# A change to a kernel

A Trainium2 kernel in raw Bass for eight cores. Each change is traced through the code before it is run; then its result is given, and at the end why.

## The inputs

From the reference program:

~~~python
D_MODEL = 1024
BATCH = 1
SEQ = 128
DEPTH = 2
DEC_BATCH = 1
DEC_SEQ = 512
PAST_LEN = 256
GRID_W = 64
HEAD_DIM = 64
RET_HEADS = 4
RWKV_HEADS = 8
MLSTM_HEADS = 4
RET_W = RET_HEADS * HEAD_DIM
RWKV_W = RWKV_HEADS * HEAD_DIM
MLSTM_W = MLSTM_HEADS * HEAD_DIM
MIX_W = RET_W + RWKV_W + MLSTM_W
RWKV_DECAY_RANK = 64
RWKV_A_RANK = 64
RWKV_GATE_RANK = 128
MLSTM_GATES = 2 * 2 * MLSTM_HEADS
RET_IN = 4 * RET_W
RWKV_IN = 3 * RWKV_W + RWKV_DECAY_RANK + RWKV_A_RANK + RWKV_GATE_RANK
MLSTM_IN = 4 * MLSTM_W + MLSTM_GATES
IN_COLS = RET_IN + RWKV_IN + MLSTM_IN
CHUNK = 128
ROPE_BASE = 10000.0
PEER_HEADS = 8
PEER_NKEYS = 128
PEER_EXPERTS = PEER_NKEYS * PEER_NKEYS
PEER_QDIM = 256
PEER_HALF = PEER_QDIM // 2
PEER_TOPK = 16
PEER_BLOCK = 128
DEEPNORM_ALPHA = (2 * DEPTH) ** 0.25
DEEPNORM_BETA = (8 * DEPTH) ** -0.25
LN_EPS = 1e-5
kernel_name = 'hybrid_ret_rwkv7_mlstm_peer_dit_step'
~~~

The reference program's inputs, by name, type and shape, before any split over the cores:

~~~text
x_prompt: float32 [1, 128, 1024]
x_sample: float32 [1, 512, 1024]
c: float32 [1, 1024]
state_ret: float32 [1, 2, 2, 4, 64, 64]
state_rwkv: float32 [1, 2, 2, 8, 64, 64]
state_mlstm_c: float32 [1, 2, 2, 4, 64, 64]
state_mlstm_n: float32 [1, 2, 2, 4, 64]
state_mlstm_m: float32 [1, 2, 2, 4]
c_ctx: float32 [1024]
w_mod: float32 [2, 1024, 6144]
b_mod: float32 [2, 6144]
w_in: float32 [2, 1024, 3856]
w_out: float32 [2, 1024, 1024]
ret_decay: float32 [2, 2, 4]
ret_gn: float32 [2, 2, 256]
rwkv_mu: float32 [2, 1792]
rwkv_w0: float32 [2, 2, 512]
rwkv_w_up: float32 [2, 2, 64, 512]
rwkv_a0: float32 [2, 2, 512]
rwkv_a_up: float32 [2, 2, 64, 512]
rwkv_g_up: float32 [2, 128, 512]
rwkv_kk: float32 [2, 512]
rwkv_ka: float32 [2, 512]
rwkv_rk: float32 [2, 512]
rwkv_gn: float32 [2, 2, 512]
mlstm_conv: float32 [2, 3, 512]
mlstm_gate_bias: float32 [2, 2, 2, 4]
mlstm_gn: float32 [2, 2, 256]
ln1: float32 [2, 2, 1024]
ln2: float32 [2, 2, 1024]
peer_wq: float32 [2, 1024, 2048]
peer_keys: float32 [2, 8, 2, 128, 128]
peer_u: float32 [2, 16384, 1024]
peer_v: float32 [2, 16384, 1024]
~~~

## The kernel

This version passes the check below. Parts that the changes do not touch are left out, as marked.

~~~python
from contextlib import ExitStack
import concourse.bass as bass
from concourse import mybir
P = 128
D_MODEL = 1024
KC = D_MODEL // P
NT = 4
TOK = NT * P
CORES = 8
LAT_CORES = 6
PRE_CORES = CORES - LAT_CORES
OWN_TILES = NT // 2
HALF_CORES = LAT_CORES // 2
HALF = OWN_TILES * P
LAT_ROWS = -(-HALF // HALF_CORES)
PRE_ROWS = P // PRE_CORES
OWN = 88
DEPTH = 2
# ... lines 19 to 23 left out
EXPERTS = P * P
# ... lines 25 to 31 left out
DENSE = NT - 1
TD = DENSE * P
NBATCH = TD // NB
GRP = 4
NGRP = P // GRP
NPRM = 46
AHEAD = GRP - 1
HID = GRP - 1
EXP_AFTER = (9, 17, 26)
# ... lines 41 to 50 stand in the diff
U32 = mybir.dt.uint32
F32R = mybir.dt.float32r
ALU = mybir.AluOpType
ACT = mybir.ActivationFunctionType
AX = mybir.AxisListType.X
ds = bass.ds
def tile(nc, ctx, name, shape, dt=F32):
    return ctx.enter_context(nc.sbuf_tensor(f"{name}_{nc.next_id()}", shape, dt))
class Chain:
    def __init__(self, eng, sem, before=0):
        self.eng, self.sem, self.before, self.n = eng, sem, before, 0
    def inc(self, ins):
        self.n += 1
        ins.then_inc(self.sem, 1)
    def sync(self):
        self.eng.wait_ge(self.sem, self.before + self.n)
    def __call__(self, ins):
        self.inc(ins)
        self.sync()
class Phase:
# ... lines 71 to 79 left out
    def sb(self, name, shape, dt=F32):
        return tile(self.nc, self.ctx, name, shape, dt)
# ... lines 82 to 96 left out
            def _(sp):
                for to, given in loads:
                    sp.dma_start(to, given).then_inc(ph.sem("loaded"), 16)
                sp.wait_ge(ph.sem("loaded"), 16 * len(loads))
        ph.meet()
def build(nc, D):
    with ExitStack() as ctx:
        def sb(name, shape, dt=F32):
            return tile(nc, ctx, name, shape, dt)
        PS = ctx.enter_context(nc.psum_tensor("PS", [P, 8, 512], F32))
        ident = sb("ident", [P, P])
# ... lines 108 to 116 left out
        row_loaded = [ctx.enter_context(nc.semaphore(f"row{b}_loaded")) for b in range(BUFS_DENSE + BUFS_OWN)]
# ... lines 118 to 120 left out
        for layer in range(DEPTH):
            last = layer == DEPTH - 1
            src = X if layer else D["x"]
            with ExitStack() as mixer:
                def mb(name, shape, dt=F32):
                    return tile(nc, mixer, name, shape, dt)
                B = {"chan": mb("chan", [P, CT, COLS]),
# ... lines 128 to 130 left out
                    hh, hl = tile(nc, part, "h_hi", [P, KC, TOK], F32R), tile(nc, part, "h_lo", [P, KC, TOK], F32R)
# ... lines 132 to 137 left out
                B["Y"] = mb("Y", [P, NT, D_MODEL])
# ... lines 139 to 146 left out
            with ExitStack() as ex:
                def eb(name, shape, dt=F32):
                    return tile(nc, ex, name, shape, dt)
                if last:
                    hrow = eb("hrow", [P, D_MODEL])
                    picks = eb("picks", [P, 3, P])
                    with nc.sbuf_tensor("h3T", [P, KC, P], F32) as h3T:
                        normalise(nc, XOWN, h3T, modT, 16, PS, ident, 1)
# ... lines 155 to 161 stand in the diff
                    picks = eb("picks", [P, 3, P])
                    hh, hl = eb("hh", [P, KC, TOK], F32R), eb("hl", [P, KC, TOK], F32R)
                    with nc.sbuf_tensor("h2T", [P, KC, TOK], F32) as h2T:
                        normalise(nc, X, h2T, modT, 16, PS, ident, NT, hh, hl)
                        token_rows(nc, h2T, DENSE, hrow, PS, ident)
                    with nc.sbuf_tensor("slots", [P, 3, TD], F32) as slots:
                        route(nc, D, layer, hh, hl, PS, ident, NT, picks, slots)
                    ffn = eb("ffn", [P, NT, D_MODEL])
                    experts(nc, D, layer, hh, hl, ffn, hrow, picks, row_loaded[:BUFS_DENSE], PS)
                    finish(nc, D, layer, ffn, X, X, grow, PS, ones, NT, (modT, scond, ident))
MOD_W = 2 * D_MODEL
# ... lines 173 to 181 left out
        mm = pe.matmul(PS[0:1, bank + c, :], scond[:, n % KC, :], wm[:, n % 3, c * 512:(c + 1) * 512], start=(n % KC == 0), stop=False)
# ... lines 183 to 200 left out
        mm = pe.transpose(PS[:, 4, j:j + 1], M["mrow"][:, j * P:(j + 1) * P], ident[0:1, 0:1])
# ... lines 202 to 206 left out
def keep_columns(dve, S, cols, modT, first):
# ... lines 208 to 210 left out
    scale = modT[:, first + 8:first + 16]
    dve.tensor_scalar(scale, scale, 1.0, None, ALU.add).then_inc(S("mod_ready"), 1)
    dve.wait_ge(S("mod_ready"), 2)
def normalise(nc, X, hT, modT, first, PS, ident, nt, hi=None, lo=None, columns=None):
    with Phase(nc, "x_loaded stats_ready var_ready root_ready inv_ready norm_ready turned cols_act cols_dve hi_ready lo_ready " + ("cond_loaded silu_ready " + MOD_COLUMNS if columns else "")) as ph:
        S = ph.sem
# ... lines 217 to 226 left out
        def turned(t, k):
# ... lines 228 to 231 left out
        with nc.Block() as block:
            @block.sync
            def _(sp):
                if columns:
                    sp.dma_start(cond[:], D["cond"]).then_inc(S("cond_loaded"), 16)
                    load_columns(sp, S, D, 0, M)
                else:
                    load_rows(sp)
            @block.vector
            def _(dve):
# ... lines 242 to 253 left out
                def norm(t):
                    if t >= 2:
                        dve.wait_ge(S("turned"), t - 1)
                    dve.tensor_scalar(xn[:, t % 2, :], x[:, t, :], mv[:, t, 0:1], rs[:, 1, t:t + 1], ALU.subtract, ALU.mult).then_inc(S("norm_ready"), 1)
# ... lines 258 to 280 left out
            def _(act):
# ... lines 282 to 287 left out
                for t in range(nt):
                    act.wait_ge(S("turned"), t + 1)
                    for k in range(HALF_K):
                        act.activation(hT[:, k, cols(t)], turned(t, k), ACT.Identity,
                                       scale=modT[:, first + 8 + k:first + 9 + k], bias=modT[:, first + k:first + k + 1]).then_inc(S("cols_act"), 1)
# ... lines 293 to 298 left out
            def _(pe):
                if columns:
                    pe.wait_ge(S("silu_ready"), 1)
                    make_columns(pe, S, PS, scond, ident, ones, M)
                    pe.wait_ge(S("mod_ready"), 2)
                for t in range(nt):
                    pe.wait_ge(S("norm_ready"), t + 1)
                    for k in range(KC):
                        mm = pe.transpose(turned(t, k), xn[:, t % 2, k * P:(k + 1) * P], ident[:])
                    mm.then_inc(S("turned"), 1)
        ph.meet()
def project_in(nc, D, layer, hh, hl, B, edge, PS):
    chan, tokm, prm = B["chan"], B["tokm"], B["prm"]
    NCH, TW = len(TOKEN_PARTS), max(w for _, w, _ in TOKEN_PARTS)
    own = layer == DEPTH - 1
# ... lines 314 to 322 left out
    with Phase(nc, "prm_loaded pads_zero wa_loaded wb_loaded ta_loaded tb_loaded hi_ready split acc_ready acc_read tacc_ready tacc_read edge_cut") as ph:
        S = ph.sem
# ... lines 325 to 330 left out
        with nc.Block() as block:
# ... lines 332 to 398 left out
            def _(dve):
# ... lines 400 to 409 left out
                second = chan[:, :, P + 1:P + 2]
# ... lines 411 to 414 left out
def prepare(nc, D, layer, B, modT, scond, grow, PS, ident, ones):
    chan, tokm, prm, kkn, gates = B["chan"], B["tokm"], B["prm"], B["kkn"], B["gates"]
    with Phase(nc, "c_loaded shifted conv_ready silu_done low_done key_ready square_ready sums_ready root_ready z_ready ln_ready "
                   "bias_loaded w0_loaded w1_loaded w2_loaded w_used rows_ready rows_kept cols_ready mod_ready dve_step act_step") as ph:
        S = ph.sem
# ... lines 420 to 435 left out
        with nc.Block() as block:
            @block.sync
            def _(sp):
                for to, given in loads:
                    sp.dma_start(to, given).then_inc(S("c_loaded"), 16)
                sp.dma_start(bmod[:], D["b_mod"][layer][0:1, MOD_W:3 * MOD_W]).then_inc(S("bias_loaded"), 16)
                load_mod(sp, S, D, layer, wm, (1, 2))
# ... lines 443 to 486 left out
            def _(act):
# ... lines 488 to 496 left out
                for part in range(2):
                    act.wait_ge(S("rows_ready"), part + 1)
                    rows = PS[0:1, 4 * part:4 * part + 4, :].rearrange("p b n -> p (b n)")
# ... lines 500 to 527 left out
def rwkv(nc, D, layer, B, keep, PS, ident, ones):
    with ExitStack() as ctx:
        W = {n: tile(nc, ctx, "r_" + n, s) for n, s in {
            "tri": [P, 2, 257],
            "strict": [P, 2, P], "near": [P, 2, P],
            "incl": [P, 2, P], "strictT": [P, 2, P],
            "lvl": [P, 4, P],
            "lora": [P, 2, 512],
# ... lines 536 to 546 left out
        with Phase(nc, "loaded zeroed") as ph:
            with nc.Block() as block:
                @block.sync
                def _(sp):
                    for to, given in loads:
                        sp.dma_start(to, given).then_inc(ph.sem("loaded"), 16)
                    sp.wait_ge(ph.sem("loaded"), 16 * len(loads))
                @block.gpsimd
                def _(pool):
                    zeroed = [B["Y"], B["rwkv_hist"], B["la_hist"], B["m_hist"]]
                    for part in zeroed:
                        pool.memset(part[:], 0.0).then_inc(ph.sem("zeroed"), 1)
                    pool.wait_ge(ph.sem("zeroed"), len(zeroed))
# ... lines 560 to 568 left out
def rwkv_tiles(nc, B, W, PS, ident, ones, keep, slots):
# ... lines 570 to 576 left out
    with Phase(nc, "dve_step " + " ".join(f"{n}{d}" for n in names.split() for d in range(2))) as ph:
        def S(name, d):
            return ph.sem(f"{name}{d}")
# ... lines 580 to 585 left out
        with nc.Block() as block:
            @block.scalar
            def _(act):
                def minus_rhs(half, d):
                    act.wait_ge(S("rh_ready", d), half + 1)
                    act.activation(W["L"][d][:, 0:2, :].rearrange("p j (x n) -> p x j n", x=2), parity(d, 0, HD), ACT.Copy,
                                   scale=-1.0).then_inc(S("rhn_ready", d), 1)
# ... lines 593 to 650 left out
            def _(dve):
                ch = Chain(dve, ph.sem("dve_step"))
                def start_state(d, js):
                    kept = keep[:, ds(steps[d], 1), way[d]]
# ... lines 655 to 679 left out
                for half in range(2):
                    for d in range(2):
                        E, G = W["E"][d], W["G"][d]
# ... lines 683 to 688 left out
                    for d in range(2):
                        L, E, ET = W["L"][d], W["E"][d], W["ET"][d]
# ... lines 691 to 736 left out
            def _(pool):
                for half in range(2):
                    for k, out in enumerate(("E", "ET", "E")):
                        for d in range(2):
                            last = (S("pow_ready", d), 3 * half + 3), (S("zp_ready", d), 3 * half + 3), (S("merge_ready", d), 6 * half + 1)
                            pool.wait_ge(*last[k])
                            pool.tensor_tensor(W[out][d][:], W["L"][d][:], bc(W["lvl"][:, k + 1, :], 1, 4), ALU.mult).then_inc(S("lm_ready", d), 1)
            @block.tensor
            def _(pe):
# ... lines 746 to 760 left out
                def step_out(half, d):
                    KR, G, s0, vt, L = (W[n][d] for n in ("KR", "G", "s0", "vt", "L"))
# ... lines 763 to 804 left out
                for half in range(2):
# ... lines 806 to 822 left out
                    for k in range(4):
                        for d in range(2):
                            E, ET, Z = (W[n][d] for n in ("E", "ET", "Z"))
# ... lines 826 to 877 left out
        def sb(name, shape, dt=F32):
            return tile(nc, ctx, name, shape, dt)
        W = {n: sb("l_" + n, s) for n, s in {
            "cum": [P, 2, P], "negm": [P, 2, P], "dist": [P, 2, P], "pos": [P, 2, 3],
            "rdec": [P, 8], "wret": [P, 2, 4, P], "fret": [P, 2, 3, 4],
            "state": [P, 2, 4, HD + 1],
            "m": [P, 2, 4]}.items()}
# ... lines 885 to 898 left out
                def _(pool):
                    for d in range(2):
                        pool.memset(W["va"][d][:], 1.0).then_inc(S("zeroed"), 1)
                    pool.wait_ge(S("zeroed"), 2)
                @block.sync
                def _(sp):
                    for to, given in loads:
                        sp.dma_start(to, given).then_inc(S("loaded"), 16)
                    sp.wait_ge(S("loaded"), 16 * len(loads))
                @block.scalar
                def _(act):
                    act.wait_ge(S("loaded"), 16 * len(loads))
                    act.activation(W["rdec"][:], W["rdec"][:], ACT.Exp).then_inc(S("lg_ready"), 1)
                    act.wait_ge(S("dist_ready"), 1)
                    act.activation(W["wret"][:], W["wret"][:], ACT.Exp).then_inc(S("w_ready"), 1)
                    act.activation(W["fret"][:], W["fret"][:], ACT.Exp).then_inc(S("w_ready"), 1)
                    act.wait_ge(S("w_ready"), 2)
# ... lines 916 to 950 left out
        S = ph.sem
        with nc.Block() as block:
            @block.gpsimd
            def _(pool):
                for d in dirs:
                    for i, c0 in enumerate((512, ML_V)):
                        pool.tensor_copy(W["va"][d][:, 4 * i:4 * i + 4, 0:HD], tokm[:, ds(tiles[d], 1), c0:c0 + 256].rearrange("p a (h n) -> p (a h) n", h=4)).then_inc(S("v_ready"), 1)
# ... lines 958 to 996 left out
                    dve.tensor_tensor(diag[:], bc(ident[:], 1, 4), bc(c[:], 2, P), ALU.mult).then_inc(S("diag_ready"), 1)
# ... lines 998 to 1096 left out
def mix_out(nc, D, layer, B, src, dst, grow, PS, ident, ones, sel=None, own_idx=None, own_loaded=None):
# ... lines 1098 to 1100 left out
    own = sel is not None
    nt = OWN_TILES if own else NT
    outs, ys = (1, nt) if own else (nt, 2)
    with Phase(nc, SEMS) as ph:
        S = ph.sem
        W = {n: ph.sb("m_" + n, s) for n, s in {
            "wo": [P, KC, D_MODEL], "gup": [P, 512], "gn": [P, 2, D_MODEL], "ln": [P, 2, D_MODEL], "hsel": [P, 2],
            "gb": [P, D_MODEL], "x": [P, D_MODEL], "y": [P, ys, D_MODEL], "sq": [P, D_MODEL], "T": [P, KC, P],
            "rk": [P, 4, P], "sil": [P, 256], "og": [P, 256], "bon": [P, 8],
            "mean": [P, 16], "var": [P, 2, 16], "st": [P, 2, 6], "mv": [P, 2, 4]}.items()}
# ... lines 1111 to 1113 left out
        with nc.Block() as block:
# ... lines 1115 to 1158 left out
            def _(act):
# ... lines 1160 to 1173 left out
                def second(t):
# ... lines 1175 to 1187 left out
            def _(pe):
# ... lines 1189 to 1199 left out
                def turn(t):
# ... lines 1201 to 1203 left out
                    for k in range(KC):
                        turned, cols = PS[:, 6 + k // 4, (k % 4) * P:(k % 4 + 1) * P], slice(k * P, (k + 1) * P)
# ... lines 1206 to 1236 left out
            def _(dve):
# ... lines 1238 to 1265 left out
                def second(t):
# ... lines 1267 to 1292 left out
def route(nc, D, layer, hh, hl, PS, ident, nt, picks, slots=None):
    with ExitStack() as ctx:
        iota = tile(nc, ctx, "iota", [P, P])
        with ExitStack() as c2:
# ... lines 1297 to 1301 left out
            with Phase(nc, "e_ready exp_ready slots_ready slots_kept turned dve_step u0_loaded u1_loaded uhi_ready u_split h_ready gelu_ready "
                           "ahead0_stored ahead1_stored ahead2_stored ahead3_stored") as ph:
                K = {n: ph.sb("k_" + n, s, dt) for n, s, dt in (
# ... lines 1305 to 1315 left out
def queries_own(nc, D, layer, hT, scores, iota, PS):
    BUFS = 4
    with Phase(nc, "k_loaded acc_ready q_ready s_ready s_read " + " ".join(f"w{b}_loaded" for b in range(BUFS))) as ph:
        S = ph.sem
# ... lines 1320 to 1324 left out
            def _(sp):
                for g in range(16):
                    if g >= BUFS:
                        sp.wait_ge(S("acc_ready"), g - BUFS + 1)
                    sp.dma_start(wt[:, g % BUFS], D["wq"][layer, g]).then_inc(S(f"w{g % BUFS}_loaded"), 16)
                    if g == 0:
                        sp.dma_start(keys[:], D["keys"][layer]).then_inc(S("k_loaded"), 16)
                        sp.dma_start(iota[:], D["c_iota"]).then_inc(S("k_loaded"), 16)
# ... lines 1333 to 1369 left out
        S = ph.sem
# ... lines 1371 to 1377 left out
            def _(sp):
                sp.dma_start(keys[:], D["keys"][layer]).then_inc(S("k_loaded"), 16)
                sp.dma_start(iota[:], D["c_iota"]).then_inc(S("k_loaded"), 16)
                for i in range(0, 8):
                    for b in range(2):
                        sp.wait_ge(S("split"), i * 2 + b + 1)
                        sp.dma_start(wt[:, b], D["wq"][layer, i * 2 + b]).then_inc(S(WL[b]), 16)
# ... lines 1385 to 1415 left out
            def _(pool):
                pool.sem_inc(S("split"), 2)
                for i in range(0, 8):
                    for b in range(2):
                        pool.wait_ge(S("hi_ready"), i * 2 + b + 1)
                        pool.tensor_tensor(wl[:, b], wt[:, b], wh[:, b].bitcast(F32), ALU.subtract).then_inc(S("split"), 1)
            @block.scalar
            def _(act):
                for i in range(0, 8):
                    for b in range(2):
                        act.wait_ge(S(WL[b]), i * 16 + 16)
                        act.wait_ge(S("acc_ready"), i * 2 + b + 1)
                        act.activation(wh[:, b], wt[:, b], ACT.Copy).then_inc(S("hi_ready"), 1)
# ... lines 1429 to 1450 left out
def top_pairs(nc, D, ph, K, scores, slots, picks, iota, PS, ident, nt, ahead):
    S = ph.sem
    NEG = -3.0e38
    with nc.Block() as block:
# ... lines 1455 to 1471 left out
        def _(pool):
            for h in range(NGRP if ahead else 0):
                pool.wait_ge(S("uhi_ready"), h + 1)
                pool.tensor_tensor(K["ul"][:, h % 2].rearrange("p k n -> p (k n)"), K["u"][:, h % 2, :],
                                   K["uh"][:, h % 2].rearrange("p k n -> p (k n)").bitcast(F32), ALU.subtract).then_inc(S("u_split"), 1)
# ... lines 1477 to 1502 left out
        def _(dve):
# ... lines 1504 to 1525 left out
            def best(t):
# ... lines 1527 to 1537 left out
                ch.inc(dve.tensor_scalar(K["hi"][:], K["ti"][:], 3, None, ALU.logical_shift_right))
                ch(dve.tensor_scalar(K["lo"][:], K["ti"][:], 2, None, ALU.logical_shift_right))
                dve.tensor_tensor(tv[:], tv[:], bc(K["max"][:], 2, TOPK), ALU.subtract).then_inc(S("e_ready"), 1)
                at, row, start = K["at"][:], K["row"][:], K["start"][:]
                ch.inc(dve.tensor_copy(row, K["hi"][:]))
                ch(dve.tensor_copy(start, K["lo"][:]))
# ... lines 1544 to 1563 left out
                    ch(dve.tensor_tensor(K["one"][:], bc(hl[:, x].rearrange("p h k -> p (h k)"), 2, TOPK), bc(iota[:, 0:TOPK], 1, P), ALU.is_equal))
                    ch(dve.tensor_tensor(one4, one4, bc(i2[:, :, x, :], 2, TOPK), ALU.mult))
                    ch(dve.tensor_reduce(sl[:, x, :], K["one"][:], AX, ALU.add))
                dve.wait_ge(S("exp_ready"), t + 1)
                ch(dve.tensor_reduce(K["sum"][:], tv[:], AX, ALU.add))
                ch(dve.reciprocal(K["sum"][:], K["sum"][:]))
                dve.tensor_tensor(sl[:, 2, :].rearrange("p (h k) -> p h k", h=8), tv[:], bc(K["sum"][:], 2, TOPK), ALU.mult).then_inc(S("slots_ready"), 1)
# ... lines 1571 to 1604 left out
def spread(nc, D, slots, iota, PS):
    OCT = 8
    SLOTS = 4
    SETS = NB // OCT
    QB = NB // 4
    with Phase(nc, "cur_ready eq_ready a_ready b_ready w_ready w_read s0_stored s1_stored") as ph:
        S = ph.sem
        cur = ph.sb("cur", [P, 2, 3, NB])
        A, Bh = ph.sb("A", [P, SLOTS, OCT, P]), ph.sb("Bh", [P, SLOTS, OCT, P])
        Wt = ph.sb("Wt", [P, 2, P, NB])
        with nc.Block() as block:
            @block.scalar
            def _(act):
                for b in range(2):
                    act.sem_inc(S(f"s{b}_stored"), 16)
                def load(n, b):
                    act.activation(cur[:, b], slots[:, :, ds(n * NB, NB)], ACT.Copy).then_inc(S("cur_ready"), 1)
                def evacuate(i, b):
                    act.wait_ge(S(f"s{b}_stored"), i * 16 + 16)
                    for q in range(QB):
                        act.wait_ge(S("w_ready"), i * 2 * QB + b * QB + q + 2 * SLOTS + 1)
                        act.activation(Wt[:, b, :, 4 * q:4 * q + 4], PS[:, q % 8, :].rearrange("p (t e) -> p e t", t=4), ACT.Copy).then_inc(S("w_read"), 1)
# ... lines 1627 to 1636 left out
            def _(dve):
                dve.sem_inc(S("w_ready"), 2 * SLOTS)
                for i in range(0, NBATCH // 2):
                    for b in range(2):
                        dve.wait_ge(S("cur_ready"), i * 2 + b + 1)
                        for n in range(SETS):
                            s = (b * SETS + n) % SLOTS
                            rows = slice(n * OCT, (n + 1) * OCT)
                            dve.wait_ge(S("w_ready"), i * 2 * QB + b * QB + 2 * n + 2)
                            dve.tensor_tensor(A[:, s], bc(cur[:, b, 0, rows], 2, P), bc(iota[:], 1, OCT), ALU.is_equal).then_inc(S("eq_ready"), 1)
                            dve.tensor_tensor(Bh[:, s], bc(cur[:, b, 1, rows], 2, P), bc(iota[:], 1, OCT), ALU.is_equal).then_inc(S("b_ready"), 1)
            @block.gpsimd
            def _(pool):
                for i in range(0, NBATCH // 2):
                    for b in range(2):
                        for n in range(SETS):
                            s = (b * SETS + n) % SLOTS
                            pool.wait_ge(S("eq_ready"), i * 2 * SETS + b * SETS + n + 1)
                            pool.tensor_tensor(A[:, s], A[:, s], bc(cur[:, b, 2, n * OCT:(n + 1) * OCT], 2, P), ALU.mult).then_inc(S("a_ready"), 1)
# ... lines 1656 to 1671 left out
            def _(sp):
                for i in range(0, NBATCH // 2):
                    for b in range(2):
                        sp.wait_ge(S("w_read"), i * 2 * QB + (b + 1) * QB + 8)
                        sp.dma_start(D["wts"][i * 2 + b], Wt[:, b]).then_inc(S(f"s{b}_stored"), 16)
                for b in range(2):
                    sp.wait_ge(S(f"s{b}_stored"), 16 * (NBATCH // 2) + 16)
        ph.meet()
def experts(nc, D, layer, hh, hl, ffn, hrow, picks, row_loaded, PS):
    UB = 3
    SEMS = ("u0_loaded u1_loaded u2_loaded v0_loaded v1_loaded v2_loaded v3_loaded g_loaded a0_loaded a1_loaded uhi_ready u_split vhi_ready v_split v_last_split h_ready gelu_ready "
            "wf_ready whi_ready w_split o_ready o_read dve_step ")
    with Phase(nc, SEMS + GATHERED) as ph:
        S = ph.sem
        u = ph.sb("u", [P, UB, KC * P])
        uh, ul = ph.sb("uh", [P, 2, KC, P], F32R), ph.sb("ul", [P, 2, KC, P], F32R)
        v = ph.sb("v", [P, GRP, D_MODEL])
        vh, vl = ph.sb("vh", [P, GRP, D_MODEL], F32R), ph.sb("vl", [P, GRP, D_MODEL], F32R)
        g = ph.sb("g", [P, NBATCH, GRP, NB])
# ... lines 1691 to 1700 stand in the diff
        def tile_of(h):
            return h // HID * GRP + h % HID
        with nc.Block() as block:
            @block.sync
            def _(sp):
                for i in range(NGRP):
                    for e in range(GRP):
                        if e < HID:
# ... lines 1709 to 1717 left out
                        sp.dma_start(v[:, e, :], pv[:, t, :]).then_inc(S(f"v{e}_loaded"), 16)
# ... lines 1719 to 1724 left out
            def _(pe):
                def hidden(h):
                    pe.wait_ge(S("u_split"), h + 1)
                    if h >= 2:
                        pe.wait_ge(S("gelu_ready"), h - 1)
# ... lines 1730 to 1754 left out
            def _(act):
                def u_hi(h):
# ... lines 1757 to 1759 left out
                    act.activation(uh[:, h % 2].rearrange("p k n -> p (k n)"), u[:, h % UB, :], ACT.Copy).then_inc(S("uhi_ready"), 1)
                def step(i, e):
                    t, h = i * GRP + e, i * HID + e
                    if e < HID:
# ... lines 1764 to 1768 left out
                        act.activation(ge[:, h % 2, :], PS[:, h % 2, 0:TD], ACT.Gelu).then_inc(S("gelu_ready"), 1)
# ... lines 1770 to 1774 left out
                    act.activation(vh[:, e, :], v[:, e, :], ACT.Copy).then_inc(S("vhi_ready"), 1)
                    act.wait_ge(S("wf_ready"), t + 1)
                    act.activation(wh[:, e, :], wf[:, e % 2, :], ACT.Copy).then_inc(S("whi_ready"), 1)
# ... lines 1778 to 1782 left out
            def _(pool):
                pool.memset(ffn[:, 0:DENSE, :], 0.0).then_inc(S("o_read"), 1)
                for acc in (W["out"], W["sum"][:]):
                    pool.memset(acc, 0.0).then_inc(S("acc_zero"), 1)
                pool.wait_ge(S("index_ready"), 1)
                for n in range(ROWS):
                    fetch_row(pool, S, D, W, n)
                for i in range(NGRP):
                    for e in range(LAST):
                        pool.wait_ge(S("vhi_ready"), i * GRP + e + 1)
                        pool.tensor_tensor(vl[:, e, :], v[:, e, :], vh[:, e, :].bitcast(F32), ALU.subtract).then_inc(S("v_split"), 1)
# ... lines 1794 to 1797 left out
            def _(dve):
                def u_lo(h):
                    dve.wait_ge(S("uhi_ready"), h + 1)
                    b = h % 2
                    dve.tensor_tensor(ul[:, b].rearrange("p k n -> p (k n)"), u[:, h % UB, :], uh[:, b].rearrange("p k n -> p (k n)").bitcast(F32),
                                      ALU.subtract).then_inc(S("u_split"), 1)
                def add_outputs(i):
                    dve.wait_ge(S("o_read"), i * OT + 1)
                    row = i * ROWS
                    for o in range(OT):
# ... lines 1808 to 1810 left out
                        row = upto
                        dve.wait_ge(S("o_ready"), i * OT + o + 1)
                        acc = ffn[:, o // 2, (o % 2) * 512:(o % 2 + 1) * 512]
                        dve.tensor_tensor(acc, acc, PS[:, 4 + o % 4, :], ALU.add).then_inc(S("o_read"), 1)
                def step(i, e):
# ... lines 1816 to 1820 left out
                    if e < HID:
                        dve.wait_ge(S("gelu_ready"), h + 1)
# ... lines 1823 to 1825 left out
                        act = ga[:, i % 2, :]
                    dve.wait_ge(S("g_loaded"), i * 16 + 16)
                    if t >= 2:
                        dve.wait_ge(S("w_split"), t - 1)
                    dve.tensor_tensor(wf[:, e % 2, :].rearrange("p (n t) -> p n t", t=NB), act.rearrange("p (n t) -> p n t", t=NB),
                                      g[:, :, e, :], ALU.mult).then_inc(S("wf_ready"), 1)
                    if e == LAST:
                        dve.wait_ge(S("vhi_ready"), t + 1)
# ... lines 1834 to 1846 stand in the diff
    with Phase(nc, "turned kept") as ph:
        S = ph.sem
        with nc.Block() as block:
            @block.tensor
            def _(pe):
                for k in range(KC):
                    mm = pe.transpose(PS[:, k // 4, (k % 4) * P:(k % 4 + 1) * P], hT[:, k, t * P:(t + 1) * P], ident[:])
                mm.then_inc(S("turned"), 1)
            @block.scalar
            def _(act):
                act.wait_ge(S("turned"), 1)
                act.activation(hrow[:], PS[:, 0:2, :].rearrange("p b n -> p (b n)"), ACT.Copy).then_inc(S("kept"), 1)
# ... lines 1859 to 1958 stand in the diff
        S = ph.sem
        W = {n: ph.sb("f_" + n, s) for n, s in {"x": [P, nt, D_MODEL], "ln": [P, 2, D_MODEL], "st": [P, 2, 6], "mv": [P, nt, 4],
                                                 "gb": [P, D_MODEL]}.items()}
        if following:
            modT, scond, ident = following
            M = mod_tiles(ph)
        with nc.Block() as block:
            @block.sync
            def _(sp):
                for t in range(nt):
                    sp.dma_start(W["x"][:, t, :], src[t]).then_inc(S("x_loaded"), 16)
                sp.dma_start(W["ln"][:], row_bc(D["ln2"], layer)).then_inc(S("w_loaded"), 16)
                if following:
                    load_columns(sp, S, D, layer + 1, M)
            @block.tensor
            def _(pe):
                for i in range(2):
                    mm = pe.matmul(PS[:, 6 + i, :], ones[0:1, :], grow[:, 1, i * 512:(i + 1) * 512], start=True, stop=True)
                mm.then_inc(S("gb_made"), 1)
                if following:
                    make_columns(pe, S, PS, scond, ident, ones, M)
            @block.scalar
            def _(act):
                act.wait_ge(S("gb_made"), 1)
                act.activation(W["gb"][:], PS[:, 6:8, :].rearrange("p b n -> p (b n)"), ACT.Copy).then_inc(S("gbs_ready"), 1)
                for t in range(nt):
                    act.wait_ge(S("var_ready"), t + 1)
                    act.activation(W["mv"][:, t, 2:3], W["mv"][:, t, 2:3], ACT.Sqrt).then_inc(S("root_ready"), 1)
                for t in range(nt):
                    act.wait_ge(S("row_ready"), t + 1)
                    act.dma_start(dst[t], ffn[:, t, :]).then_inc(S("stored"), 16)
                act.wait_ge(S("stored"), 16 * nt)
            @block.gpsimd
            def _(pool):
                for t in range(nt):
                    pool.wait_ge(S("gbs_ready"), 1)
                    pool.tensor_tensor(ffn[:, t, :], ffn[:, t, :], W["gb"][:], ALU.mult).then_inc(S("scaled"), 1)
                pool.wait_ge(S("w_loaded"), 16)
                for t in range(nt):
                    pool.wait_ge(S("norm_ready"), t + 1)
                    pool.tensor_tensor(ffn[:, t, :], ffn[:, t, :], W["ln"][:, 0, :], ALU.mult).then_inc(S("gain_done"), 1)
                    pool.wait_ge(S("gain_done"), t + 1)
                    pool.tensor_tensor(ffn[:, t, :], ffn[:, t, :], W["ln"][:, 1, :], ALU.add).then_inc(S("row_ready"), 1)
            @block.vector
            def _(dve):
                ch = Chain(dve, S("dve_step"))
                dve.wait_ge(S("x_loaded"), 16 * nt)
                for t in range(nt):
                    dve.wait_ge(S("scaled"), t + 1)
                    ch(dve.scalar_tensor_tensor(ffn[:, t, :], W["x"][:, t, :], ALPHA, ffn[:, t, :], ALU.mult, ALU.add))
                    norm_rows(dve, S, ch, ffn[:, t, :], W["st"], W["mv"][:, t], t)
                if following:
                    turn_rows(dve, S, PS, modT, M)
# ... lines 2012 to 2040 left out
def core_constants(np, core):
# ... lines 2042 to 2044 left out
    own = own_rows(np, core)
# ... lines 2046 to 2059 left out
def core_layouts(np, I, core):
    L = DEPTH
    latent = core < LAT_CORES
    A = {}
# ... lines 2064 to 2072 left out
    def turned(a):
# ... lines 2074 to 2076 left out
    rw, ret, mc, mn, mm = [turned(a) for a in state]
# ... lines 2078 to 2084 left out
    A["prm"] = np.concatenate([
        cols(I["rwkv_mu"], 14), turned(I["rwkv_a0"]).reshape(L, 2, 4, P).transpose(0, 3, 1, 2).reshape(L, P, 8),
        cols(I["rwkv_kk"], 4), cols(I["rwkv_ka"], 4), cols(I["rwkv_rk"], 4),
        turned(I["mlstm_conv"]).reshape(L, 3, 4, P).transpose(0, 3, 2, 1).reshape(L, P, 12)], -1)
    A["gbias"] = np.repeat(turned(I["mlstm_gate_bias"]).reshape(L, 1, 16), P, 1)
    A["lora"] = turned(np.concatenate([I["rwkv_w_up"], I["rwkv_a_up"]], 2)).transpose(0, 2, 1, 3)
    A["w0"] = turned(I["rwkv_w0"]).reshape(L, 1, 2, 512)
    A["ret_decay"] = turned(I["ret_decay"]).reshape(L, 8)
    return {n: np.ascontiguousarray(a) for n, a in A.items()}
def layouts(np, I):
    L = DEPTH
    A = {}
    A["b_mod"] = I["b_mod"].reshape(L, 1, -1)
    A["w_mod"] = I["w_mod"]
    w = I["w_in"].reshape(L, KC, P, -1)
    ch = np.concatenate([w[..., 1024:2816], w[..., 2816:3328]], -1).reshape(L, KC, P, CT, P)
    A["w_ch"] = ch.transpose(0, 3, 2, 1, 4)
    A["w_out"] = I["w_out"]
    A["g_up"] = I["rwkv_g_up"]
    A["gn"] = np.concatenate([I["ret_gn"], I["rwkv_gn"], I["mlstm_gn"]], -1)
    A["ln1"], A["ln2"] = I["ln1"], I["ln2"]
# ... lines 2106 to 2113 stand in the diff
def kernel(**inputs):
    import numpy as np
    import concourse.bacc as bacc
    from concourse.bass_utils import run_bass_kernel_spmd as run
    I = {n: np.asarray(a) for n, a in inputs.items()}
    shared = {**layouts(np, I), **constants(np)}
    maps = [{**shared, **core_layouts(np, I, core), **core_constants(np, core)} for core in range(CORES)]
    nc = bacc.Bacc("TRN2", target_bir_lowering=False, num_devices=CORES)
    D = {n: nc.dram_tensor(n, a.shape, U32 if n == "c_own" else F32, kind="ExternalInput").ap() for n, a in maps[0].items()}
# ... lines 2123 to 2126 left out
    own = [out[c]["y"][0, :min(LAT_ROWS, HALF - c % HALF_CORES * LAT_ROWS)] for c in range(LAT_CORES)]
    latent = np.concatenate([*own[:HALF_CORES], np.concatenate(own[HALF_CORES:])[::-1]])
    prompt = np.concatenate([out[LAT_CORES + c]["y"][0, :PRE_ROWS] for c in range(PRE_CORES)])
# ... lines 2130 to 2142 left out
~~~

## The check

Each version is built for the chip and then run in the instruction-level simulator with its race detector on. The run must end, and the outputs must be finite and agree with the reference within bounds. A version can fail by a data race, a semaphore race, a deadlock, NaN or inf, wrong values, a read of memory that it has not written, or a refusal by the build. The simulator fills memory that was never written with NaN and refuses most reads of bytes that still belong to an earlier tile.

## Change 1, to the kernel above

~~~diff
--- before.py
+++ after.py
@@ -41,10 +41,9 @@
 TURN_AFTER = (17, 27)
 CAND_ROWS = ((0, 0, 1, 16), (16, 1, 4, 8), (40, 4, 8, 4), (56, 8, 16, 1))
 CANDS = 64
-PE_EVERY = 4
 HALF_K = KC // 2
 BUFS_DENSE = 8
-BUFS_OWN = 16
+BUFS_OWN = 14
 EPS = 1e-5
 ALPHA = (2 * DEPTH) ** 0.25
 F32 = mybir.dt.float32
@@ -155,7 +154,7 @@
                         token_rows(nc, h3T, 0, hrow, PS, ident)
                         route(nc, D, layer, h3T, None, PS, ident, 1, picks)
                     ffn = eb("ffn", [P, 1, D_MODEL])
-                    gathered(nc, D, layer, hrow, picks, ffn[:, 0, :], row_loaded[BUFS_DENSE:], PS, ident)
+                    gathered(nc, D, hrow, picks, ffn[:, 0, :], row_loaded[BUFS_DENSE:], PS, ident)
                     finish(nc, D, layer, ffn, XOWN, D["y"], grow, PS, ones, 1, None)
                 else:
                     hrow = eb("hrow", [P, D_MODEL])
@@ -1691,10 +1690,10 @@
         ge, wf = ph.sb("ge", [P, 2, TD]), ph.sb("wf", [P, 2, TD])
         ga = ph.sb("ga", [P, 2, TD])
         wh, wl = ph.sb("wh", [P, GRP, TD], F32R), ph.sb("wl", [P, GRP, TD], F32R)
-        W = gather_tiles(ph, hrow, picks, ffn[:, DENSE, :], P, row_loaded, 2 * P)
+        W = gather_tiles(ph, hrow, picks, ffn[:, DENSE, :], row_loaded)
         ROWS = 2 * P // NGRP
         ut, wts = D["ut"], D["wts"]
-        pv = D["pv"].rearrange("(l a e) n -> l a e n", l=DEPTH, a=P)[layer]
+        pv = D["pv"].rearrange("(a e) n -> a e n", a=P)
         OT = 2 * DENSE
         NHID = NGRP * HID
         LAST = GRP - 1
@@ -1834,13 +1833,13 @@
                         dve.tensor_tensor(vl[:, e, :], v[:, e, :], vh[:, e, :].bitcast(F32), ALU.subtract).then_inc(S("v_last_split"), 1)
                     dve.wait_ge(S("whi_ready"), t + 1)
                     dve.tensor_tensor(wl[:, e, :], wf[:, e % 2, :], wh[:, e, :].bitcast(F32), ALU.subtract).then_inc(S("w_split"), 1)
-                expert_numbers(dve, S, Chain(dve, S("dve_step")), W, layer)
+                expert_numbers(dve, S, Chain(dve, S("dve_step")), W)
                 u_lo(0)
                 for i in range(NGRP):
                     for e in range(GRP):
                         step(i, e)
                 add_outputs(NGRP - 1)
-                join_sums(dve, S, W, PS)
+                join_sums(dve, S, W)
                 dve.wait_ge(S("o_read"), NGRP * OT + 1)
         ph.meet()
 def token_rows(nc, hT, t, hrow, PS, ident):
@@ -1859,100 +1858,130 @@
                 act.wait_ge(S("kept"), 1)
         ph.meet()
 GATHERED = "index_ready dots dots_gelu weight_ready added acc_zero "
-def gather_tiles(ph, hrow, picks, out, rows, row_loaded, pe_every):
+def gather_tiles(ph, hrow, picks, out, row_loaded):
     bufs = len(row_loaded)
     W = {n: ph.sb("x_" + n, [P, P]) for n in ("number", "dot", "weight")}
     W |= {"index": ph.sb("x_index", [P, P], U32), "ring": ph.sb("x_ring", [P, bufs, D_MODEL]), "sum": ph.sb("x_sum", [P, D_MODEL])}
-    W |= {"hrow": hrow, "picks": picks, "out": out, "rows": slice(0, rows), "bufs": bufs, "row_loaded": row_loaded, "pe_every": pe_every}
+    W |= {"hrow": hrow, "picks": picks, "out": out, "bufs": bufs, "row_loaded": row_loaded}
     return W
 def fetch_row(pool, S, D, W, n):
     b, free = n % W["bufs"], n - W["bufs"] + 1
     if free > 0:
         pool.wait_ge(S("dots"), min(free, P))
     if free > P:
-        by_pe = (free - P) // W["pe_every"]
-        pool.wait_ge(S("added"), free - P - by_pe)
-        if by_pe:
-            pool.wait_ge(S("pe_added"), by_pe)
-    where = bass.IndirectOffsetOnAxis(W["index"][W["rows"], n % P:n % P + 1], 0)
-    pool.indirect_dma_start(W["ring"][W["rows"], b, :], None, D["pu" if n < P else "pv"], where).then_inc(W["row_loaded"][b], 16)
-def expert_numbers(dve, S, ch, W, layer):
+        pool.wait_ge(S("added"), free - P)
+    where = bass.IndirectOffsetOnAxis(W["index"][:, n % P:n % P + 1], 0)
+    pool.indirect_dma_start(W["ring"][:, b, :], None, D["pu" if n < P else "pv"], where).then_inc(W["row_loaded"][b], 16)
+def expert_numbers(dve, S, ch, W):
     ch(dve.memset(W["dot"][:], 0.0))
     ch(dve.scalar_tensor_tensor(W["number"][:], W["picks"][:, 0, :], float(P), W["picks"][:, 1, :], ALU.mult, ALU.add))
-    ch(dve.tensor_scalar(W["number"][:], W["number"][:], float(layer * EXPERTS), None, ALU.add))
     dve.tensor_copy(W["index"][:], W["number"][:]).then_inc(S("index_ready"), 1)
 def dot_gelu(act, S, W):
     act.wait_ge(S("dots"), P)
     act.activation(W["dot"][:], W["dot"][:], ACT.Gelu).then_inc(S("dots_gelu"), 1)
-def of_pe(W, s):
-    return s % W["pe_every"] == W["pe_every"] - 1
 def use_row(dve, S, W, n):
-    r, b = W["rows"], n % W["bufs"]
-    row = W["ring"][r, b, :]
+    b = n % W["bufs"]
+    row = W["ring"][:, b, :]
     if n == P:
         dve.wait_ge(S("dots_gelu"), 1)
         dve.tensor_tensor(W["weight"][:], W["dot"][:], W["picks"][:, 2, :], ALU.mult).then_inc(S("weight_ready"), 1)
         dve.wait_ge(S("weight_ready"), 1)
         dve.wait_ge(S("acc_zero"), 2)
-    if n >= P and of_pe(W, n - P):
-        return
     dve.wait_ge(W["row_loaded"][b], 16 * (n // W["bufs"] + 1))
     if n < P:
-        dve.tensor_tensor_reduce(row, row, W["hrow"][r, :], 1.0, 0.0, ALU.mult, ALU.add, W["dot"][r, n:n + 1]).then_inc(S("dots"), 1)
+        dve.tensor_tensor_reduce(row, row, W["hrow"][:], 1.0, 0.0, ALU.mult, ALU.add, W["dot"][:, n:n + 1]).then_inc(S("dots"), 1)
     else:
         s = n - P
-        before = s - s // W["pe_every"]
-        acc = (W["out"], W["sum"])[before % 2][r]
-        if before >= 2:
-            dve.wait_ge(S("added"), before - 1)
-        dve.scalar_tensor_tensor(acc, row, W["weight"][r, s:s + 1], acc, ALU.mult, ALU.add).then_inc(S("added"), 1)
-def join_sums(dve, S, W, PS):
-    r, own = W["rows"], P - P // W["pe_every"]
-    dve.wait_ge(S("added"), own)
-    dve.tensor_tensor(W["out"][r], W["out"][r], W["sum"][r, :], ALU.add).then_inc(S("added"), 1)
-    dve.wait_ge(S("added"), own + 1)
-    if own < P:
-        dve.wait_ge(S("pe_added"), P - own)
-        dve.tensor_tensor(W["out"][r], W["out"][r], PS[r, 0:2, :].rearrange("p b n -> p (b n)"), ALU.add).then_inc(S("added"), 1)
-        dve.wait_ge(S("added"), own + 2)
-def gathered(nc, D, layer, hrow, picks, out, row_loaded, PS, ident):
-    with Phase(nc, GATHERED + "dve_step diag_ready pe_added") as ph:
+        acc = (W["out"], W["sum"][:])[s % 2]
+        if s >= 2:
+            dve.wait_ge(S("added"), s - 1)
+        dve.scalar_tensor_tensor(acc, row, W["weight"][:, s:s + 1], acc, ALU.mult, ALU.add).then_inc(S("added"), 1)
+def join_sums(dve, S, W):
+    dve.wait_ge(S("added"), P)
+    dve.tensor_tensor(W["out"], W["out"], W["sum"][:], ALU.add).then_inc(S("added"), 1)
+    dve.wait_ge(S("added"), P + 1)
+def gathered(nc, D, hrow, picks, out, row_loaded, PS, ident):
+    BUFS = len(row_loaded)
+    with Phase(nc, "turned kept index_ready zeroed h_hi h_lo one_ready told dots gelu_ready weight_ready added") as ph:
         S = ph.sem
-        W = gather_tiles(ph, hrow, picks, out, OWN, row_loaded, PE_EVERY)
-        diag = ph.sb("x_diag", [P, 2, OWN])
-        r = W["rows"]
-        turns = [s for s in range(P) if of_pe(W, s)]
+        number, index = ph.sb("x_number", [P, P]), ph.sb("x_index", [P, P], U32)
+        second, gate = ph.sb("x_second", [P, P]), ph.sb("x_gate", [P, P])
+        ring = ph.sb("x_ring", [P, BUFS, 2 * D_MODEL])
+        hi, lo = ph.sb("x_hi", [P, D_MODEL], F32R), ph.sb("x_lo", [P, D_MODEL], F32R)
+        one = ph.sb("x_one", [P, P], F32R)
+        dot, act_of = ph.sb("x_dot", [P, OWN]), ph.sb("x_act", [P, OWN])
+        spot = ph.sb("x_spot", [P, 2, 2 * OWN])
+        told = lambda n: PS[:, 2 * (n % 2):2 * (n % 2) + 2, :].rearrange("p b n -> p (b n)")
+        sums = PS[0:OWN, 4:6, :]
+        u_row = lambda n: ring[:, n % BUFS, 0:D_MODEL]
+        v_row = lambda n, c: ring[:, n % BUFS, D_MODEL + c * 512:D_MODEL + (c + 1) * 512]
         with nc.Block() as block:
             @block.gpsimd
             def _(pool):
-                for acc in (out, W["sum"][:]):
-                    pool.memset(acc, 0.0).then_inc(S("acc_zero"), 1)
-                pool.wait_ge(S("index_ready"), 1)
-                for n in range(2 * P):
-                    fetch_row(pool, S, D, W, n)
+                pool.memset(spot[:], 0.0).then_inc(S("zeroed"), 1)
+                pool.memset(out, 0.0).then_inc(S("zeroed"), 1)
+                pool.wait_ge(S("index_ready"), 2)
+                for n in range(OWN):
+                    if n >= BUFS:
+                        pool.wait_ge(S("added"), n - BUFS + 1)
+                    pool.indirect_dma_start(ring[:, n % BUFS, :], None, D["puv"], bass.IndirectOffsetOnAxis(index[:, n:n + 1], 0)).then_inc(row_loaded[n % BUFS], 16)
+            @block.tensor
+            def _(pe):
+                def tell(n):
+                    if n >= 2:
+                        pe.wait_ge(S("dots"), n - 1)
+                    for c in range(2):
+                        for i, half in enumerate((hi, lo)):
+                            mm = pe.matmul(PS[:, 2 * (n % 2) + c, :], one[:, n:n + 1].to_broadcast([P, P]), half[:, c * 512:(c + 1) * 512],
+                                           start=(i == 0), stop=(i == 1))
+                    mm.then_inc(S("told"), 1)
+                for i in range(3):
+                    mm = pe.transpose(PS[:, 5 + i, 0:P], picks[:, i, :], ident[:])
+                mm.then_inc(S("turned"), 1)
+                pe.wait_ge(S("one_ready"), 1)
+                pe.wait_ge(S("h_lo"), 1)
+                tell(0)
+                tell(1)
+                for n in range(OWN):
+                    if n + 2 < OWN:
+                        tell(n + 2)
+                    pe.wait_ge(S("weight_ready"), n + 1)
+                    pe.wait_ge(row_loaded[n % BUFS], 16 * (n // BUFS + 1))
+                    for c in range(2):
+                        mm = pe.matmul(sums[:, c, :], spot[:, n % 2, OWN - n:2 * OWN - n], v_row(n, c), start=(n == 0), stop=(n == OWN - 1))
+                    mm.then_inc(S("added"), 1)
             @block.vector
             def _(dve):
-                expert_numbers(dve, S, Chain(dve, S("dve_step")), W, layer)
-                for n in range(2 * P):
-                    use_row(dve, S, W, n)
-                join_sums(dve, S, W, PS)
+                dve.wait_ge(S("kept"), 1)
+                dve.scalar_tensor_tensor(number[:], PS[:, 5, 0:P], float(P), second[:], ALU.mult, ALU.add).then_inc(S("index_ready"), 1)
+                dve.wait_ge(S("index_ready"), 1)
+                dve.tensor_copy(index[:], number[:]).then_inc(S("index_ready"), 1)
+                dve.wait_ge(S("h_hi"), 1)
+                dve.tensor_tensor(lo[:], hrow[:], hi[:].bitcast(F32), ALU.subtract).then_inc(S("h_lo"), 1)
+                for n in range(OWN):
+                    dve.wait_ge(S("told"), n + 1)
+                    dve.wait_ge(row_loaded[n % BUFS], 16 * (n // BUFS + 1))
+                    dve.tensor_tensor_reduce(u_row(n), u_row(n), told(n), 1.0, 0.0, ALU.mult, ALU.add, dot[:, n:n + 1]).then_inc(S("dots"), 1)
+                dve.wait_ge(S("zeroed"), 2)
+                dve.wait_ge(S("added"), OWN)
+                dve.tensor_copy(out[0:OWN], sums.rearrange("p b n -> p (b n)")).then_inc(S("dots"), 1)
+                dve.wait_ge(S("dots"), OWN + 1)
             @block.scalar
             def _(act):
-                dot_gelu(act, S, W)
-                act.wait_ge(S("weight_ready"), 1)
-                for i, s in enumerate(turns):
-                    if i >= 2:
-                        act.wait_ge(S("pe_added"), i - 1)
-                    act.activation(diag[r, i % 2, :], ident[r, r], ACT.Copy, scale=W["weight"][r, s:s + 1]).then_inc(S("diag_ready"), 1)
-            @block.tensor
-            def _(pe):
-                for i, s in enumerate(turns):
-                    b = (P + s) % W["bufs"]
-                    pe.wait_ge(W["row_loaded"][b], 16 * ((P + s) // W["bufs"] + 1))
-                    pe.wait_ge(S("diag_ready"), i + 1)
-                    for c in range(2):
-                        mm = pe.matmul(PS[r, c, :], diag[r, i % 2, :], W["ring"][r, b, c * 512:(c + 1) * 512], start=(i == 0), stop=(i == len(turns) - 1))
-                    mm.then_inc(S("pe_added"), 1)
+                act.activation(hi[:], hrow[:], ACT.Copy).then_inc(S("h_hi"), 1)
+                act.activation(one[:], ident[:], ACT.Copy).then_inc(S("one_ready"), 1)
+                act.wait_ge(S("turned"), 1)
+                act.activation(second[:], PS[:, 6, 0:P], ACT.Copy).then_inc(S("kept"), 1)
+                act.activation(gate[:], PS[:, 7, 0:P], ACT.Copy).then_inc(S("kept"), 1)
+                act.wait_ge(S("kept"), 2)
+                act.wait_ge(S("zeroed"), 1)
+                for n in range(OWN):
+                    act.wait_ge(S("dots"), n + 1)
+                    act.activation(act_of[:, n:n + 1], dot[:, n:n + 1], ACT.Gelu).then_inc(S("gelu_ready"), 1)
+                    act.wait_ge(S("gelu_ready"), n + 1)
+                    if n >= 2:
+                        act.wait_ge(S("added"), n - 1)
+                    act.activation(spot[:, n % 2, OWN:OWN + 1], act_of[:, n:n + 1], ACT.Copy, scale=gate[:, n:n + 1]).then_inc(S("weight_ready"), 1)
         ph.meet()
 def finish(nc, D, layer, ffn, src, dst, grow, PS, ones, nt, following):
     with Phase(nc, "x_loaded w_loaded gb_made gbs_ready scaled var_ready root_ready norm_ready gain_done row_ready stored dve_step " + (MOD_COLUMNS if following else "")) as ph:
@@ -2106,8 +2135,8 @@
     A["wq"] = I["peer_wq"].reshape(L, KC, P, 16, P).transpose(0, 3, 2, 1, 4)
     A["keys"] = I["peer_keys"].reshape(L, 16, P, P).transpose(0, 3, 1, 2)
     A["ut"] = I["peer_u"][0].reshape(P, NGRP, GRP, KC, P).transpose(1, 4, 2, 3, 0)
-    A["pu"] = I["peer_u"].reshape(L * EXPERTS, D_MODEL)
-    A["pv"] = I["peer_v"].reshape(L * EXPERTS, D_MODEL)
+    A["pu"], A["pv"] = I["peer_u"][0], I["peer_v"][0]
+    A["puv"] = np.concatenate([I["peer_u"][1], I["peer_v"][1]], -1)
     return {n: np.ascontiguousarray(a) for n, a in A.items()}
 OUTS = {"y": (1, P, D_MODEL), "o_rwkv": (DEPTH, P, NT, 2, 4, HD), "o_la": (DEPTH, P, NT, 2, 4, HD + 1), "o_m": (DEPTH, NT, 2, 4)}
 SCRATCH = {"x_work": (NT, P, D_MODEL), "x_own": (1, P, D_MODEL), "wts": (NBATCH, P, P, NB), "ahead": (NGRP, P, TD)}
~~~

### Trace

**Step 1. The hunks in order.**
- Constants: `PE_EVERY` goes; `BUFS_OWN` goes 16 → 14, and with it the length of `row_loaded[BUFS_DENSE:]`.
- Call site: `gathered` loses `layer`.
- `experts`: shorter `gather_tiles`, `expert_numbers` and `join_sums` calls; `pv` is viewed as one layer's `(a e) n`.
- Helpers: the PE share, the row slice, the layer offset and `pe_added` disappear.
- `gathered` is rewritten. It loops over 88 tokens with 128 slots on partitions, a ring `[P, 14, 2048]`, `told` in banks 0-3, `sums` in banks 4-5, transposes in 5-7, and twelve phase semaphores.
- Host: `pu` and `pv` are layer 0 only; `puv` is layer 1, u beside v.

**Step 2. Dense layer helpers.** `experts` passed `pe_every` 256. For s ≤ 127 the old `s // 256` was 0 and `of_pe` needed s = 255, so the PE took no rows. With bufs 8, n = 255 gives free = 248, and the wait is `added` ≥ 120, as before. The largest old `by_pe` was (248-128)//256 = 0. `join_sums` waits 128, then 129. The offset was `layer * EXPERTS` = 0 in layer 0, the only layer that reaches `experts`. `D["pu"]` and `D["pv"]` keep the right rows there. These helpers compute what they did.

**Step 3. Names.** `W["out"]` is already an AP, `ffn[:, DENSE, :]`, so dropping `[r]` is sound. Printed uses of `PE_EVERY` and `pe_added` are all removed. Every name passed to `S()` in the new `gathered` is in its Phase string. The lines of `experts` that call `use_row` and `dot_gelu` are left out, but those signatures are unchanged.

**Step 4. Space.** The ring is 14·2048·4 = 114688 B. Four `[P,P]` tiles are 2048, `hi` and `lo` 8192, `one` 512, `dot` and `act_of` 704, `spot` 2·176·4 = 1408: 127552 B in all. With `hrow`, `picks` and `ffn` it is 137280 B. The dense phase holds far more: `hh`/`hl` 32768, `vh`/`vl` 32768, ring 32768, v 16384, `uh`/`ul` 16384, `ffn` 16384 and others, near 199 KB over the same base. Space is no issue.

**Step 5. Are the indices right?** `picks` is `[token, 3, slot]`. The transposes put `[slot, token]` in `PS[:, 5..7, 0:P]`. ACT waits `turned` and copies bank 6 to `second`. DVE waits `kept` ≥ 1, which ACT's first increment meets since its queue is FIFO, then computes bank5·128 + `second`. This takes one PSUM tensor input, so the PSUM page's limit of one holds. It waits `index_ready` 1, copies to U32, and Pool waits 2. Numbers stay below 16384, the row count of `puv`. Column n holds token n's 128 experts.

**Step 6. Could bank 5 be overwritten too soon?** `sums` covers banks 4-5. PE's first such matmul waits `weight_ready` 1, hence `dots` 1, which DVE issues after its own wait on `index_ready` 1. The bank-5 read had completed. Between these, PE writes only banks 0-3, while ACT reads 6 and 7, so no bank is shared at once.

**Step 7. `tell`.** The stationary operand is `one[:, n:n+1]` with step 0 over 128 columns; the moving one is `hi` or `lo`, 512 wide. out[m, j] = Σk ident[k,n]·half[k,j] = half[n,j] on every partition. Both operands are F32R and written as F32R by ACT or DVE. Each bank gets `start` at i=0 and `stop` at i=1, one group per bank. PE waits `h_lo` 1, which follows `h_hi`, and `one_ready` 1.
Rows 88-127 of `hrow` are multiplied by zero, so NaN there would spread. Who writes them? `token_rows` evacuates all 128 partitions, from the normalised `XOWN` tile. The XOWN writer inside `mix_out` is left out, but the old version converted all 128 picks rows to integers and `finish` handles all 128 rows of it. Nothing printed leaves those rows unwritten.

**Step 8. `told` buffers.** tell(0) uses banks 0-1, tell(1) 2-3. tell(2) waits `dots` ≥ 1 (token 0 read); tell(3), issued in trip 1, waits `dots` ≥ 2; tell(87), in trip 85, waits `dots` ≥ 86 (token 85, same banks). DVE trip n waits `told` n+1. While DVE reads one pair, PE can write only the other. `tensor_tensor_reduce` has one SBUF and one PSUM input, all starting at partition 0, and `dot[:, n:n+1]` is fully written before ACT reads it.

**Step 9. Ring reuse.** Gathers 0-13 are free. Gather 14 waits `added` ≥ 1, gather 50 waits ≥ 37, gather 87 waits ≥ 74, the increment of token 73, slot 73%14 = 3 = 87%14. `added` n+1 follows matmul n, which follows `weight_ready`, `gelu_ready` and `dots` n+1, so the u half is finished too, in-place write included. DVE and PE both wait `16*(n//14+1)`; for 87 that is 112, seven gathers. Only one DMA per semaphore is in flight, so the shared-semaphore warning of the Trainium skill's DMA: Bandwidth & Descriptors is met. These semaphores served no earlier phase, since layer 0 takes the first 8. Indirect DMA is on Pool, as it must be.

**Step 10. `spot`.** Width 176, written column 88. n=0 reads 88:176, position 0. n=44 reads 44:132, position 44. n=87 reads 1:89, position 87. The rest remains zero from Pool's memset, which ACT awaits by `zeroed` ≥ 1 and PE sees through `weight_ready`. ACT trip 2 rewrites buffer 0 after `added` ≥ 1; trip 87 waits ≥ 86, token 85. `gate` is awaited by `kept` 2 and `act_of` by `gelu_ready`. Thus `added` orders each reuse.

**Step 11. Accumulation.** `start` is true only at n=0, in bank 4 (c=0) and bank 5 (c=1), different zero regions. The interleaved `tell` starts clear bits in banks 0-3 only, since the Trainium skill's PSUM — Partial Sum Buffer limits a clear to one bank. Output partitions 0:88 fit M=88; both operands are F32. Row n collects Σ weight·v plus exact zeros from other tokens.

**Step 12. A cycle?** PE trip n: `tell(n+2)` needs `dots` n+1, which needs `told` n+1 (earlier) and gather n. Gather n needs `added` n-13. ACT trip n needs `added` n-1, done by PE trip n-2. All lead backwards. Start-up: PE transposes without waiting, ACT makes `hi` and `one` before `turned`, DVE's wait on `kept` comes after nothing ACT needs. No cycle forms.

**Step 13. End.** DVE waits `zeroed` 2 and `added` 88, then copies 88 rows; rows 88-127 of `out` hold zeros, so `finish` reads written data. `dots` 89 has no other waiter left to confuse. On the host, `puv` columns 0:1024 are u and 1024:2048 are v, matching `u_row` and `v_row`.

**Step 14. Weighing.** No fault was found. The riskiest new access is the gather into a ring slot whose v half PE reads and whose u half DVE rewrites; `pool.wait_ge(S("added"), n - BUFS + 1)` closes it. Residual risk lies in the zero-step F32R stationary operand and unseen rows 88-127. The forecast is a pass.

Verdict before the run: it passes the check (chance of passing: 83 in 100).

### Result

The version passed the check. It also gave the right result on a Trainium2 chip.

## Why change 1 passed

A near version read memory that it had not written, or went out of bounds:

~~~text
RuntimeError: Attempt to read data for sbuf tensor ffn_25511 (id: 413) accessed memory that's potentially conflicting with
  - h3T (line 152, 
~~~

From that version to this one:

~~~diff
--- before.py
+++ after.py
@@ -1920,4 +1920,5 @@
             def _(pool):
                 pool.memset(spot[:], 0.0).then_inc(S("zeroed"), 1)
+                pool.memset(out, 0.0).then_inc(S("zeroed"), 1)
                 pool.wait_ge(S("index_ready"), 2)
                 for n in range(OWN):
@@ -1962,4 +1963,5 @@
                     dve.wait_ge(row_loaded[n % BUFS], 16 * (n // BUFS + 1))
                     dve.tensor_tensor_reduce(u_row(n), u_row(n), told(n), 1.0, 0.0, ALU.mult, ALU.add, dot[:, n:n + 1]).then_inc(S("dots"), 1)
+                dve.wait_ge(S("zeroed"), 2)
                 dve.wait_ge(S("added"), OWN)
                 dve.tensor_copy(out[0:OWN], sums.rearrange("p b n -> p (b n)")).then_inc(S("dots"), 1)
~~~

The weak place is the height of `ffn`. `gathered` produces 88 rows: `dve.tensor_copy(out[0:OWN], ...)` fills partitions 0 to 87, while `finish` runs `pool.tensor_tensor(ffn[:, t, :], ffn[:, t, :], W["gb"][:], ALU.mult)` over all 128. Rows 88 to 127 need another writer, and `pool.memset(out, 0.0)` is the only one.

The near version lacks that line and its wait. Its message names a read of `ffn` bytes that potentially conflict with `h3T`. That tile's `with` closes before `ffn` is allocated, so `ffn` can reuse its space, and the unwritten rows still belong to it. The reading instruction is not named; it is likely the first multiply in `finish`. The deciding rule is the checker's refusal of a read of an earlier tile's bytes, shown by the message. In the kernel before the change, memsets of `out` and `W["sum"]` covered all rows.

The memset also overlaps rows 0 to 87 with the final copy, across Pool and DVE. `dve.wait_ge(S("zeroed"), 2)` orders the copy after both memsets.

Ring reuse holds by `pool.wait_ge(S("added"), n - BUFS + 1)`: that count follows PE's read of the v half and, through `weight_ready` and `gelu_ready`, DVE's in-place work on the u half.

The trace in hindsight. The forecast was right. Step 13 decided it: it found that `out` rows 88-127 are filled by the memset and that DVE waits `zeroed` 2 before copying. It did not say that the bytes could be an earlier tile's, which the near run shows. Step 7 rested on left-out lines for rows 88-127 of XOWN, as did step 3 for the callers of `use_row` and `dot_gelu`. The simulator pass settles that those `hrow` rows are readable there and not NaN; the chip's right result settles the zero-step F32R stationary operand for this kernel.

To carry over. When a rewritten phase produces fewer partitions than its consumer reads, find the writer of the remaining rows, and the wait that orders that fill against the write it overlaps.
